# A change to a kernel

A Trainium2 kernel in Tile. Each change is traced through the code before it is run; then its result is given, and at the end why.

## The inputs

From the reference program:

~~~python
D_MODEL = 2048
BATCH = 1
SEQ = 256
DEPTH = 1
N_MIXERS = 2
EXPAND = 2
BRANCH_WIDTH = EXPAND * D_MODEL
SC_WIDTH = 3
LRU_CONV_WIDTH = 4
LRU_HEAD_DIM = 256
LRU_HEADS = BRANCH_WIDTH // LRU_HEAD_DIM
RGLRU_C = 8.0
N_CONV_LAYERS = (DEPTH + 1) // N_MIXERS
N_LRU_LAYERS = DEPTH // N_MIXERS
EPS = 1e-6
kernel_name = "hybrid_shortconv_rglru_adaln"
_drawn_inputs = setup_inputs
def setup_inputs(seed: int = 0) -> dict:
    key = jax.random.key(seed)
    ks = jax.random.split(key, 24)
    D, E, H, Dh = D_MODEL, BRANCH_WIDTH, LRU_HEADS, LRU_HEAD_DIM
    nA, nB = N_CONV_LAYERS, N_LRU_LAYERS
    f32 = jnp.float32
    n = lambda k, shape, s: jax.random.normal(k, shape, f32) * s
    x = jax.random.normal(ks[0], (BATCH, SEQ, D), f32)
    c = jax.random.normal(ks[1], (BATCH, D), f32)
    norm_g = 1.0 + n(ks[2], (DEPTH, D), 0.02)
    ada_w = n(ks[3], (DEPTH, D, 3 * D), 0.5 * D ** -0.5)
    ada_b = n(ks[4], (DEPTH, 3 * D), 0.02)
    sc_w_in = n(ks[5], (nA, D, 4 * E), D ** -0.5)
    sc_conv_w = n(ks[6], (nA, SC_WIDTH, E), SC_WIDTH ** -0.5)
    sc_w_out = n(ks[7], (nA, E, D), E ** -0.5)
    lru_w_in = n(ks[8], (nB, D, 2 * E), D ** -0.5)
    lru_conv_w = n(ks[9], (nB, LRU_CONV_WIDTH, E), LRU_CONV_WIDTH ** -0.5)
    lru_conv_b = n(ks[10], (nB, E), 0.02)
    lru_w_a = n(ks[11], (nB, H, Dh, Dh), Dh ** -0.5)
    lru_b_a = n(ks[12], (nB, H, Dh), 0.02)
    lru_w_x = n(ks[13], (nB, H, Dh, Dh), Dh ** -0.5)
    lru_b_x = n(ks[14], (nB, H, Dh), 0.02)
    a_pow_c = jax.random.uniform(ks[15], (nB, E), f32, minval=0.9, maxval=0.999)
    a0 = a_pow_c ** (1.0 / RGLRU_C)
    lru_lambda = jnp.log(a0) - jnp.log1p(-a0)
    lru_w_out = n(ks[16], (nB, E, D), E ** -0.5)
    final_g = 1.0 + n(ks[17], (D,), 0.02)
    return {
        "x": x, "c": c, "norm_g": norm_g, "ada_w": ada_w, "ada_b": ada_b,
        "sc_w_in": sc_w_in, "sc_conv_w": sc_conv_w, "sc_w_out": sc_w_out,
        "lru_w_in": lru_w_in, "lru_conv_w": lru_conv_w, "lru_conv_b": lru_conv_b,
        "lru_w_a": lru_w_a, "lru_b_a": lru_b_a, "lru_w_x": lru_w_x, "lru_b_x": lru_b_x,
        "lru_lambda": lru_lambda, "lru_w_out": lru_w_out, "final_g": final_g,
    }
def setup_inputs(seed=0):
    import zlib
    import numpy as np
    out = dict(_drawn_inputs(seed))
    spreads = {}
    factors = {'norm_g': 5.944, 'ada_b': 2.767, 'final_g': 2.829}
    for name, (base, spread) in spreads.items():
        noise = np.random.default_rng([zlib.crc32(name.encode()), seed]).standard_normal(out[name].shape)
        drawn = base * np.exp(spread * noise) if base else spread * noise
        out[name] = __import__('jax').numpy.asarray(drawn.astype(out[name].dtype))
    for name, factor in factors.items():
        out[name] = (out[name] * factor).astype(out[name].dtype)
    return out
~~~

## The kernel

This version passes the check below.

~~~python
from contextlib import ExitStack, contextmanager
import concourse.bass as bass
import concourse.tile as tile
from concourse import mybir
from concourse._compat import with_exitstack
from concourse.masks import make_identity
F32 = mybir.dt.float32
F32R = mybir.dt.float32r
AF = mybir.ActivationFunctionType
ALU = mybir.AluOpType
P = 128
D = 2048
E = 4096
T = 256
KT = D // P
NCT = E // P
TT = T // P
EPS = 1e-6
CT = 4
NCH = 4
NS = CT * NCH
ADA = [2] * 8
QUARTERS = (1, 2, 3, 0)
SLOT = 2048
ASLOT = 1024
NSLOT = KT // CT + 4 * NCH
LOAD = 0.19
ALOAD = 1.55
PRODUCTS = 0.343
VBLOCK = 0.143
VPIECE = 1.5
VSUM = 1.22
SBLOCK = 0.119
SCOPY = 1.03
SSEED = 2.05
WLAG = 6.0
ALAG = 9.0
WAHEAD = 14.0
AAHEAD = 6.0
def plan():
    steps, ready = [], [0.0] * ADA[0]
    done = {}
    pieces = [(sum(ADA[:g]), nk, i) for g, nk in enumerate(ADA) if g for i in range(4 * nk)]
    load, pe, dve, act = 0.0, 4.0, 0.0, 0.0
    burst = SLOT // P
    def ada():
        nonlocal load, dve
        k0, nk, i = pieces.pop(0)
        steps.append(("ada", k0, nk, i))
        load = max(load, dve - AAHEAD) + ALOAD
        dve = max(dve, load + 2.0) + VPIECE
        if i == 4 * nk - 1:
            ready.extend([dve + ALAG] * nk)
    def products(n, need):
        nonlocal load, pe, dve, act
        load = max(load, pe - WAHEAD)
        pe = max(pe, need, load + min(n, burst) * LOAD + WLAG) + n * PRODUCTS
        load += n * LOAD
        act = max(act, load + 2.0) + n * SBLOCK
        dve = max(dve, load + 2.0) + n * VBLOCK
    def fill():
        while pieces and max(load, dve - AAHEAD) + ALOAD + burst * LOAD + WLAG < pe:
            ada()
    order = [(ch, q) for ch in range(NCH) for q in QUARTERS]
    new = list(order)
    while new or any(k < KT for k in done.values()):
        fill()
        hi = sum(r <= pe for r in ready)
        if new:
            p = new.pop(0)
            done[p] = 0
        else:
            old = [p for p in order if done[p] < KT]
            p = old[0] if hi == KT else min(old, key=lambda p: done[p])
            while hi == done[p]:
                while len(ready) == hi:
                    ada()
                pe = max(pe, ready[hi])
                hi = sum(r <= pe for r in ready)
        products((hi - done[p]) * CT, ready[hi - 1])
        seed = done[p] > 0 and act < dve
        if done[p] == 0:
            act += SCOPY
        elif seed:
            act += SSEED
        else:
            dve += VSUM
        steps.append(("mm", *p, done[p], hi, seed))
        done[p] = hi
    while pieces:
        ada()
    return steps
@with_exitstack
def short_conv_layer(ctx: ExitStack, tc: tile.TileContext, x, c, norm_g, ada_w, ada_b, w_in, conv_w, w_out, final_g, out):
    nc = tc.nc
    PSUM = bass.MemoryType.PSUM
    line = ctx.enter_context(tc.tile_pool(name="line", bufs=1, side="right"))
    line.tile([P, 56], F32, tag="line", name="line")
    const = ctx.enter_context(tc.tile_pool(name="const", bufs=1))
    const.tile([P, 48], F32, tag="line0", name="line0")
    adap = ctx.enter_context(tc.tile_pool(name="adap", bufs=2))
    adap.tile([P, 24], F32, tag="line1", name="line1", bufs=1)
    wpool = ctx.enter_context(tc.tile_pool(name="wpool", bufs=2))
    psum = ctx.enter_context(tc.tile_pool(name="psum", bufs=3, space=PSUM))
    hpool = ctx.enter_context(tc.tile_pool(name="hpool", bufs=1, side="right"))
    line2 = ctx.enter_context(tc.tile_pool(name="line2", bufs=1, side="right"))
    line2.tile([P, 48], F32, tag="line2", name="line2")
    slots = ctx.enter_context(tc.tile_pool(name="slots", bufs=NSLOT, side="right"))
    def slot(shape, name, dtype=F32):
        return slots.tile(shape, dtype, tag="slot", name=name)
    nth = {"raw": 0, "hi": 0, "lo": 0}
    fourth = {}
    def pad(n, name, pool=wpool):
        pool.tile([P, n], F32, tag=name, name=name, bufs=1)
    def w_tile(kind, name, dtype=F32, i=None):
        if i is None:
            size = 4 if kind in fourth else 3
            i = nth[kind] % size
            nth[kind] = i + 1
        if i == 3:
            return hpool.tile([P, SLOT + 64], dtype, tag=fourth[kind], name=name)[:, 16 : 16 + SLOT]
        return wpool.tile([P, SLOT], dtype, tag=f"{kind}{i}", name=name, bufs=1)
    pad(32, "line4")
    for i in range(3):
        w_tile("lo", "place", i=i)
    pad(32, "line3")
    for kind in ("hi", "raw"):
        for i in range(3):
            w_tile(kind, "place", i=i)
    def raw_tile(name):
        return w_tile("raw", name)
    after = mybir.DependencyInfo(mybir.DependencyClass.NoSync, mybir.DependencyReason.DATA)
    @contextmanager
    def in_order():
        traced = nc.cur_bb.bb.instructions
        n = len(traced)
        yield
        last = {}
        for ins in list(traced[n:]):
            if ins.engine in last:
                tc.add_manual_dep(ins, last[ins.engine], after, reason="in order")
            last[ins.engine] = ins.name
        ended.update(last)
    @contextmanager
    def behind(last):
        traced = nc.cur_bb.bb.instructions
        n = len(traced)
        yield
        for ins in list(traced[n:]):
            if ins.engine in last:
                tc.add_manual_dep(ins, last[ins.engine], after, reason="behind")
    lined_up = {}
    @contextmanager
    def of_kind(letter):
        traced = nc.cur_bb.bb.instructions
        n = len(traced)
        yield
        for ins in list(traced[n:]):
            lined_up.setdefault((ins.engine, letter), []).append(ins)
    def interleave(engine, letters):
        left = {k: iter(v) for (e, k), v in lined_up.items() if e == engine}
        front = None
        for letter in letters:
            ins = next(left[letter])
            if front is not None:
                tc.add_manual_dep(ins, front.name, after, reason="in the order of the letters")
            front = ins
    @contextmanager
    def later(n):
        now = tc.cur_priority
        tc.cur_priority = now + n
        yield
        tc.cur_priority = now
    def first_load(raw, k):
        col = QUARTERS[0] * E
        nc.sync.dma_start(raw[:, k * CT * P : (k + 1) * CT * P], w_in[0, k * P : (k + 1) * P, col : col + CT * P])
    ended = {}
    pinned = ctx.enter_context(ExitStack())
    pinned.enter_context(in_order())
    def rows_tile(name):
        return const.tile([96, P], F32, tag="rows", name=name)
    rows1 = rows_tile("rows1")
    HX = D // 2
    GIVE = 300
    LEAD = 80
    IDLE = (3, 5)
    ON_PE = (1, 11, 13, 15)
    xt = [[slot([P, HX], f"x{t}{dh}") for dh in range(2)] for t in range(TT)]
    nc.scalar.dma_start(rows1[64:80, :], c.rearrange("o (k p) -> (o k) p", p=P))
    for t in range(TT):
        for dh in range(2):
            nc.sync.dma_start(xt[t][dh], x[t * P : (t + 1) * P, dh * HX : (dh + 1) * HX])
    nc.scalar.dma_start(rows1[0:16, :], norm_g.rearrange("o (k p) -> (o k) p", p=P))
    nc.scalar.dma_start(rows1[16:64, :], ada_b.rearrange("o (k p) -> (o k) p", p=P))
    adas = ada_w[0].rearrange("(k p) (s f) -> p k s f", p=P, s=3)
    NK0 = ADA[0]
    first_ada = []
    for n, (j, kk) in enumerate(((0, 4), (4, 4), (8, 4), (12, 2), (14, 1), (15, 1))):
        at = w_tile(("lo", "hi")[n % 2], "at0")[:, : kk * 2 * NK0 * P]
        at = at.rearrange("p (k s f) -> p k s f", k=kk, s=2)
        for i in range(0, kk, 2):
            ks = slice(i, min(i + 2, kk))
            for s in range(2):
                nc.sync.dma_start(at[:, ks, s, :], adas[:, j : j + kk, s, 0 : NK0 * P][:, ks])
        first_ada.extend(at[:, i] for i in range(kk))
    raw0 = raw_tile("raw0")
    for k in range(NK0):
        first_load(raw0, k)
    ident = const.tile([P, P], F32, tag="ident", name="ident")
    make_identity(nc, ident)
    ones = const.tile([P, 1], F32, tag="ones", name="ones")
    nc.vector.memset(ones, 1.0)
    eps_t = const.tile([P, 1], F32, tag="eps", name="eps_t")
    nc.vector.memset(eps_t, EPS)
    vec = const.tile([P, 64], F32, tag="vec", name="vec")
    cw = const.tile([P, 96], F32, tag="cw", name="cw")
    silu_c = const.tile([P, KT], F32, tag="silu", name="silu_c")
    def turn(rows, lo, n, dst):
        tp = psum.tile([P, 512], F32, tag="sm", name="tp_v", bufs=2)[:, : n - lo]
        nc.tensor.transpose(tp, rows[lo:n, :], ident[lo:n, lo:n])
        if dst is not None:
            nc.vector.tensor_copy(dst, tp)
        return tp
    def idle(n):
        for _ in range(n):
            nc.tensor.matmul(tp_idle, ident, ones[:, 0:1].to_broadcast([P, 512]), start=True, stop=True)
    warm = const.tile([P, 1], F32, tag="warm", name="warm")
    tp_idle = psum.tile([P, 512], F32, tag="sm", name="tp_idle", bufs=2)
    silu = nc.scalar.activation(silu_c, turn(rows1, 64, 80, None), AF.Silu)
    root = nc.scalar.activation(warm, eps_t, AF.Sqrt)
    tc.add_manual_dep(root.ins, silu.ins.name, after, reason="one change of table")
    idle(IDLE[0])
    tp_v = turn(rows1, 0, 64, None)
    gT = vec[:, 0:KT]
    bias = vec[:, KT : 3 * KT].rearrange("p (s k) -> p s k", s=2)
    idle(IDLE[1])
    ssq = const.tile([P, 2, TT], F32, tag="ssq", name="ssq")
    rstd = const.tile([P, TT], F32, tag="rstd", name="rstd")
    junk = hpool.tile([P, TT, HX], F32, tag="b0", name="junk")
    for t in range(TT):
        for dh in range(2):
            if t == 0:
                sq = nc.scalar.activation(junk[:, t], xt[t][dh], AF.Square, accum_out=ssq[:, dh, t : t + 1])
                tc.add_manual_dep(sq.ins, root.ins.name, after, reason="one change of table")
            else:
                nc.vector.scalar_tensor_tensor(
                    out=junk[:, t], in0=xt[t][dh], scalar=1.0, in1=xt[t][dh], op0=ALU.mult, op1=ALU.mult,
                    accum_out=ssq[:, dh, t : t + 1],
                )
    nc.vector.tensor_copy(vec, tp_v)
    nc.vector.tensor_scalar_add(bias[:, 1], bias[:, 1], 1.0)
    nc.vector.tensor_tensor(out=rstd, in0=ssq[:, 0, :], in1=ssq[:, 1, :], op=ALU.add)
    nc.scalar.activation(rstd, rstd, AF.Sqrt, bias=eps_t, scale=1.0 / D)
    nc.vector.reciprocal(rstd, rstd)
    hT = [hpool.tile([P, SLOT + 64], F32R, tag=f"b{g}", name="hT") for g in range(3)]
    hT += [hpool.tile([P, 4 * T], F32R, tag=tag, name="hT") for tag in ("b3", "big2")]
    def tokens(k, part):
        g, i = (k // 4, k % 4) if k < 12 else (k // 2 - 3, k % 2)
        o = (2 * i + part) * T
        return hT[g][:, o : o + T]
    hh_ = [tokens(k, 0) for k in range(KT)]
    hl_ = [tokens(k, 1) for k in range(KT)]
    xs = [slot([P, CT, T], f"xs{j}") for j in range(KT // CT)]
    def turn_x(j):
        tp = psum.tile([P, CT, T], F32, tag="mm", name="tp_x")
        for i in range(CT):
            for t in range(TT):
                c0 = (j * CT + i) % 8 * P
                nc.tensor.transpose(tp[:, i, t * P : (t + 1) * P], xt[t][j // 2][:, c0 : c0 + P], ident)
        return tp
    def keep_x(j, tp):
        for i in range(CT):
            k = j * CT + i
            nc.scalar.activation(xs[j][:, i], tp[:, i], AF.Copy, scale=gT[:, k : k + 1])
    mod = const.tile([P, 2, KT], F32, tag="mod", name="mod")
    def add_biases(k0, nk, sums):
        ks = slice(k0, k0 + nk)
        sums = sums.rearrange("p (s k) -> p s k", s=2)
        nc.vector.tensor_tensor(out=mod[:, :, ks], in0=sums, in1=bias[:, :, ks], op=ALU.add)
    def high_tokens(k):
        hf = xs[k // CT][:, k % CT, :]
        nc.scalar.activation(hh_[k], hf, AF.Identity, bias=mod[:, 0, k : k + 1], scale=mod[:, 1, k : k + 1])
    def low_tokens(k):
        hf = xs[k // CT][:, k % CT, :]
        nc.vector.tensor_scalar(
            out=hf, in0=hf, scalar1=mod[:, 1, k : k + 1], scalar2=mod[:, 0, k : k + 1], op0=ALU.mult, op1=ALU.add
        )
        nc.vector.tensor_tensor(out=hl_[k], in0=hf, in1=hh_[k].bitcast(F32), op=ALU.subtract)
    def modulate(k0, nk, sums):
        with of_kind("m"):
            add_biases(k0, nk, sums)
        with of_kind("t"):
            for k in range(k0, k0 + nk):
                high_tokens(k)
                low_tokens(k)
    last_low = [None]
    def hi_tile():
        return w_tile("hi", "hi", F32R)
    def lo_tile(lo_tag="lo"):
        return w_tile(lo_tag, "lo", F32R)
    def split_hi(raw, n, hi=None):
        hi = hi_tile() if hi is None else hi
        nc.scalar.copy(hi[:, :n], raw[:, :n])
        return hi
    def split_lo(raw, n, hi, lo_tag="lo", lo=None):
        lo = lo_tile(lo_tag) if lo is None else lo
        last_low[0] = nc.vector.tensor_tensor(
            out=lo[:, :n], in0=raw[:, :n], in1=hi[:, :n].bitcast(F32), op=ALU.subtract
        )
        return hi, lo
    HALF = SLOT // 2
    other_half = [None]
    def places(n):
        if n <= HALF and other_half[0]:
            tiles, other_half[0] = other_half[0], None
            return [b[:, HALF:SLOT] for b in tiles]
        tiles = raw_tile("raw_s"), hi_tile(), lo_tile()
        other_half[0] = tiles if n <= HALF else None
        return tiles
    def split(raw, n, lo_tag="lo"):
        return split_lo(raw, n, split_hi(raw, n), lo_tag)
    sums0 = psum.tile([P, 512], F32, tag="sm", name="sum0", bufs=2)
    gv0 = adap.tile([P, 2, 2 * P], F32, tag="gv", name="gv0")[:, :, 0 : NK0 * P]
    for dh in range(2):
        for t in range(TT):
            nc.scalar.activation(xt[t][dh], xt[t][dh], AF.Copy, scale=rstd[:, t : t + 1])
    def sum0(k, rows, col, tiles=range(NK0)):
        for o in range(2 * NK0):
            if o % NK0 in tiles:
                nc.tensor.matmul(
                    sums0[:, o * P : (o + 1) * P], rows[:, o // NK0, (o % NK0) * P : (o % NK0 + 1) * P],
                    col.to_broadcast([P, P]),
                    start=k == ON_PE[0] and o == 0, stop=k is None, skip_group_check=True,
                )
    for k in range(KT):
        c_k = silu_c[:, k : k + 1]
        at, gv = first_ada[k], gv0
        if k in ON_PE:
            if k == 11:
                for j in range(3):
                    keep_x(j, turn_x(j))
                tp_3 = turn_x(3)
            sum0(k, at, c_k, (0,) if k == KT - 1 else range(NK0))
            if k < KT - 1:
                continue
            at, gv = at[:, :, P : NK0 * P], gv0[:, :, P : NK0 * P]
        if k == 0:
            nc.vector.tensor_scalar_mul(gv, at, c_k)
        else:
            nc.vector.scalar_tensor_tensor(out=gv, in0=at, scalar=c_k, in1=gv, op0=ALU.mult, op1=ALU.add)
    blocks0 = [raw0[:, k * CT * P : (k + 1) * CT * P] for k in range(NK0)]
    hi0 = []
    def first_bias(k):
        sum0(None, gv0, ones[:, 0:1], (k,))
        both = sums0.rearrange("p (s k f) -> p s k f", s=2, k=NK0)[:, :, k, 0]
        nc.vector.tensor_tensor(out=mod[:, :, k], in0=both, in1=bias[:, :, k], op=ALU.add)
    def first_tokens(k, out):
        nc.scalar.activation(out, xs[0][:, k, :], AF.Identity, bias=mod[:, 0, k : k + 1], scale=mod[:, 1, k : k + 1])
    pieces0 = []
    first_bias(0)
    nc.vector.tensor_scalar(
        out=hh_[0], in0=xs[0][:, 0, :], scalar1=mod[:, 1, 0:1], scalar2=mod[:, 0, 0:1], op0=ALU.mult, op1=ALU.add
    )
    for k in range(NK0):
        hi0.append(split_hi(blocks0[k], CT * P))
        if k:
            first_tokens(k, hh_[k])
        first_tokens(k, xs[0][:, k, :])
        pieces0.append(split_lo(blocks0[k], CT * P, hi0[k]))
        if k + 1 < NK0:
            first_bias(k + 1)
        nc.vector.tensor_tensor(out=hl_[k], in0=xs[0][:, k, :], in1=hh_[k].bitcast(F32), op=ALU.subtract)
    pinned.close()
    def conv(ct, u, cv):
        nc.scalar.activation(u, cv, AF.Copy, scale=cw[:, 64 + ct : 65 + ct])
        nc.vector.scalar_tensor_tensor(
            out=u[:, 1:T], in0=cv[:, 0 : T - 1], scalar=cw[:, 32 + ct : 33 + ct], in1=u[:, 1:T], op0=ALU.mult, op1=ALU.add
        )
        nc.vector.scalar_tensor_tensor(
            out=u[:, 2:T], in0=cv[:, 0 : T - 2], scalar=cw[:, ct : ct + 1], in1=u[:, 2:T], op0=ALU.mult, op1=ALU.add
        )
    def split_y(dst, y):
        nc.scalar.copy(dst[:, :, 0, :], y)
        nc.vector.tensor_tensor(out=dst[:, :, 1, :], in0=y, in1=dst[:, :, 0, :].bitcast(F32), op=ALU.subtract)
    FOLD = 8
    TURNS = (1064, 1300, 1556, 1850)
    acc = {}
    sums = {}
    turns = []
    def ada_piece(k0, nk, piece):
        w = nk * P
        kk = ASLOT // (2 * w)
        if piece == 0:
            sums[k0] = adap.tile([P, 2, 2 * P], F32, tag="gv", name="gv")
        gv = sums[k0][:, :, 0:w]
        j = piece * kk
        at = adap.tile([P, ASLOT], F32, tag="at", name="at", bufs=4)
        at4 = at.rearrange("p (k s f) -> p k s f", k=kk, s=2)
        with of_kind("a"):
            for s in range(2):
                nc.sync.dma_start(at4[:, :, s, :], adas[:, j : j + kk, s, k0 * P : k0 * P + w])
        with later(GIVE), of_kind("s"):
            ada_sums(j, kk, at4, gv)
        if j + kk == KT:
            with later(-LEAD):
                ada_done(k0, nk, gv)
    def ada_sums(j, kk, at4, gv):
        for i in range(kk):
            c_k = silu_c[:, j + i : j + i + 1]
            if j + i == 0:
                with behind(ended):
                    nc.vector.tensor_scalar_mul(gv, at4[:, i], c_k)
            else:
                nc.vector.scalar_tensor_tensor(out=gv, in0=at4[:, i], scalar=c_k, in1=gv, op0=ALU.mult, op1=ALU.add)
    def ada_done(k0, nk, gv):
        tp = psum.tile([P, 4, P], F32, tag="sm", name="tp_g", bufs=2)
        gs = const.tile([P, 4], F32, tag="gs", name="gs", bufs=2)
        if k0 >= FOLD:
            h = P // 2
            nc.gpsimd.dma_start(gv[0:h, 0], gv[h:P, 0], accum_op=ALU.add)
            nc.gpsimd.dma_start(gv[h:P, 1], gv[0:h, 1], accum_op=ALU.add)
            nc.gpsimd.tensor_copy(gv[h:P, 0], gv[h:P, 1])
            turns.append([nc.tensor.transpose(tp[:, k, :], gv[:, 0, k * P : (k + 1) * P], ident) for k in range(nk)])
            halves = tp[:, 0:nk, :].rearrange("p k (s f) -> p s k f", s=2)
        else:
            for o in range(2 * nk):
                nc.tensor.transpose(tp[:, o, :], gv[:, o // nk, (o % nk) * P : (o % nk + 1) * P], ident)
            halves = tp[:, 0 : 2 * nk, :].rearrange("p (s k) f -> p s k f", s=2)
        with of_kind("r"):
            nc.vector.reduce_sum(
                gs[:, 0 : 2 * nk].rearrange("p (s k) -> p s k", s=2), halves, axis=mybir.AxisListType.X
            )
        modulate(k0, nk, gs[:, 0 : 2 * nk])
    opener = [None]
    products = []
    def product(dst, hi, lo, k, i, begins, left, ends):
        w, h = ((hi, hh_), (hi, hl_), (lo, hh_))[i]
        mm = last_mm[0] = nc.tensor.matmul(dst, w, h[k], start=begins and left, stop=ends, skip_group_check=True)
        products.append(mm)
        if begins and left:
            opener[0] = mm
        elif begins:
            tc.add_manual_dep(mm.ins, opener[0].ins.name, after, reason="the bank's flags are cleared first")
    def chunk_products(bank, hi, lo, o0, k, k0, k1, seed=False, late=False, parts=(0, 1, 2)):
        begins = k == k0 and not seed
        terms = [(m, i) for i in (0, 2, 1) for m in range(CT)] if late else [(m, i) for m in range(CT) for i in parts]
        for m, i in terms:
            o = slice(o0 + m * P, o0 + (m + 1) * P)
            product(bank[:, m, :], hi[:, o], lo[:, o], k, i, begins and i == 0, m % 2 == 0, 2 in parts and k == k1 - 1 and (m, i) == terms[-1])
    last_mm = [None]
    def keep(ch, q, k0, bank, seed=False):
        if k0 == 0 or seed:
            if k0 == 0:
                acc[ch, q] = slot([P, CT, T], f"acc{ch}{q}")
            with of_kind("k"):
                nc.scalar.copy(acc[ch, q], bank)
        else:
            with of_kind("v"):
                nc.vector.tensor_tensor(out=acc[ch, q], in0=bank, in1=acc[ch, q], op=ALU.add)
    def part(ch, q, k0, k1, seed):
        col = q * E + ch * CT * P
        step = SLOT // (CT * P)
        first = k0
        bank = psum.tile([P, CT, T], F32, tag="mm", name="mm_s")
        if seed:
            with of_kind("e"):
                nc.scalar.copy(bank, acc[ch, q])
        if pieces0:
            for k in range(NK0):
                chunk_products(bank, *pieces0[k], 0, k, k0, k1, late=True)
            pieces0.clear()
            k0 = NK0
        for s0 in range(k0, k1, step):
            sk = min(step, k1 - s0)
            n = sk * CT * P
            raw, hi, lo = places(n)
            with of_kind("w"):
                nc.sync.dma_start(
                    raw[:, :n].rearrange("p (k f) -> p k f", k=sk),
                    w_in[0, s0 * P : (s0 + sk) * P, col : col + CT * P].rearrange("(k p) f -> p k f", p=P),
                )
            at = len(acc) if k0 == 0 else KT
            with behind(ended if at < 3 else {}):
                with of_kind("h"):
                    halves = 2 if at == 1 else 1
                    for i in range(0, n, n // halves):
                        o = slice(i, i + n // halves)
                        split_hi(raw[:, o], n // halves, hi[:, o])
                with of_kind("l"):
                    split_lo(raw, n, hi, lo=lo)
            for i0 in range(0, sk, 2):
                for parts in ((0, 1), (2,)) if at < KT else ((0, 1, 2),):
                    for i in range(i0, min(i0 + 2, sk)):
                        chunk_products(bank, hi, lo, i * CT * P, s0 + i, k0, k1, seed, parts=parts)
        if len(acc) == 1:
            with behind(ended), of_kind("x"):
                keep_x(3, tp_3)
        keep(ch, q, first, bank, seed)
    ys = []
    def mixed(ch):
        for h in range(0, CT, 2):
            cq, vq, gq, bq = (acc[ch, q][:, h : h + 2, :] for q in QUARTERS)
            nc.vector.tensor_tensor(out=cq, in0=cq, in1=vq, op=ALU.mult)
            nc.scalar.activation(gq, gq, AF.Silu)
            for j in range(2):
                conv(ch * CT + h + j, vq[:, j, :], cq[:, j, :])
            nc.vector.tensor_tensor(out=gq, in0=gq, in1=bq, op=ALU.mult)
            nc.vector.tensor_tensor(out=vq, in0=vq, in1=gq, op=ALU.mult)
            ys.append(slot([P, 2, 2, T], f"y{len(ys)}", F32R))
            split_y(ys[-1], vq)
    LATER = (10, 14)
    whole = [0] * NCH
    for kind, *step in plan():
        if kind == "ada":
            ada_piece(*step)
        else:
            ch, k1 = step[0], step[3]
            part(*step)
            if step[2] == 0 and len(acc) in LATER:
                with tc.issue_after(last_mm[0].ins), behind(ended):
                    if len(acc) == LATER[0]:
                        rows2 = rows_tile("rows2")
                        nc.gpsimd.dma_start(rows2[:, :], conv_w.rearrange("w (k p) -> (w k) p", p=P))
                    else:
                        with of_kind("c"):
                            turn(rows2, 0, 96, cw)
            whole[ch] += k1 == KT
            if k1 == KT and whole[ch] == 4:
                mixed(ch)
    for turned_rows, n in zip(turns, TURNS):
        tc.add_manual_dep(turned_rows[0].ins, products[n].ins.name, after, reason="the folded sums are there")
        tc.add_manual_dep(products[n + 1].ins, turned_rows[-1].ins.name, after, reason="no later")
    for mm, prior in zip(products[TURNS[0] - 96 : TURNS[-1] + 192], products[TURNS[0] - 97 :]):
        tc.add_manual_dep(mm.ins, prior.ins.name, after, reason="in written order")
    interleave(mybir.EngineType.SP, (
        "wwaawaawaawaawwwaaaawwaaaawwaawaawaaaawaawwaawwaaaaaawwaawaaaaaawaawaawaaaawaawaawaaaawaawaawaawaaaa"
        "aawwaaaawaaaawwaaaawaawaaaawwaaaawaawaaaawaawaawaaaawaawaawaa"
    ))
    interleave(nc.vector.engine, (
        "lslsslslsslssllsslssllsssslslsrmslsttttslscsssslllssllssssssvlrmssltttstslssssslsslsslssssrlsmlsttst"
        "tslslsssssslslssslsssslslrmtststtsslslsssslslsssslssrlmssslttstsstlsslsssslsslsslrmssssttlttsslssls"
    ))
    interleave(nc.scalar.engine, (
        "hhhkxxxxhkhkkhkhhkhkhhkkhkhkhttkkhkhehhkhhkekehehkttekhekehkehkehkehkehttkhehkehhkhehkhettkehhkehhke"
        "hhkehtthkehhkehhkttehhkhehkhehhketthhkehhkehhkeh"
    ))
    ys.extend(slot([P, 2, 2, T], f"y{j}", F32R) for j in range(len(ys), NCT // 2))
    gate_slots = [slot([P, 2, 4, P], f"gate{j}", F32R) for j in range(2)]
    zs = [slot([P, 2, 2, T], f"z{j}") for j in range(2)]
    dram = ctx.enter_context(tc.tile_pool(name="dram", bufs=1, space=bass.MemoryType.DRAM))
    gate_row = dram.tile([1, D], F32, tag="gate_row", name="gate_row")
    nc.gpsimd.dma_start(gate_row, ada_b[0:1, 2 * D : 3 * D])
    def gate_columns(c0, n):
        if c0 < D // 2:
            return closing[0][:, D // 2 + c0 : D // 2 + c0 + n]
        flat = gate_slots[0].rearrange("p h s f -> p (h s f)").bitcast(F32)
        return flat[:, c0 % 1024 : c0 % 1024 + n]
    def gate(dc):
        return gate_columns(dc * 512, 512)
    gate_todo = [(dc, j) for dc in range(4) for j in range(0, KT, 2)]
    gacc = [None]
    turned = zs[0][:, 0].rearrange("p a f -> p (a f)")
    def gate_piece():
        if not gate_todo:
            return
        dc, j = gate_todo.pop(0)
        at = adap.tile([P, ASLOT], F32, tag="at", name="at_g", bufs=4)
        at3 = at.rearrange("p (k f) -> p k f", k=2)
        with later(GIVE):
            gate_sums(dc, j, at3)
    def gate_sums(dc, j, at3):
        nc.sync.dma_start(at3, adas[:, j : j + 2, 2, dc * 512 : (dc + 1) * 512])
        if j == 0:
            gacc[0] = adap.tile([P, 512], F32, tag="gv", name="gacc")
        ga = gacc[0]
        for i in range(2):
            s = silu_c[:, j + i : j + i + 1]
            if j + i == 0:
                nc.vector.tensor_scalar_mul(ga, at3[:, i, :], s)
            else:
                nc.vector.scalar_tensor_tensor(out=ga, in0=at3[:, i, :], scalar=s, in1=ga, op0=ALU.mult, op1=ALU.add)
        if j + 2 == KT:
            away = 64
            while away:
                nc.gpsimd.dma_start(turned[0 : P - away], ga[away:P])
                nc.gpsimd.dma_start(turned[P - away : P], ga[0:away])
                nc.gpsimd.tensor_tensor(out=ga, in0=ga, in1=turned, op=ALU.add)
                away //= 2
            nc.gpsimd.dma_start(gate_row[0:1, dc * 512 : (dc + 1) * 512], ga[0:1], accum_op=ALU.add)
    KP = 8
    EP = 4
    W = 512
    SEVEN = range(8, 16)
    SEVEN_2 = range(10, 16)
    forms = {}
    ended_silu = [None]
    def token_forms(pair, u):
        sums = zs[0][:, 1].rearrange("p a (b f) -> p (a b) f", f=P)
        a11, a12 = u[:, 0, 0:P], u[:, 1, 0:P]
        a21, a22 = u[:, 0, P:T], u[:, 1, P:T]
        s1n, s2, s3, s4 = (sums[:, j] for j in range(4))
        nc.vector.scalar_tensor_tensor(out=s1n, in0=a21, scalar=-1.0, in1=a22, op0=ALU.mult, op1=ALU.subtract)
        nc.vector.scalar_tensor_tensor(out=s2, in0=s1n, scalar=-1.0, in1=a11, op0=ALU.mult, op1=ALU.subtract)
        nc.vector.tensor_tensor(out=s3, in0=a11, in1=a21, op=ALU.subtract)
        nc.vector.tensor_tensor(out=s4, in0=a12, in1=s2, op=ALU.subtract)
        if pair < 10:
            form = gate_slots[pair - 8]
            hi, lo = form[:, 0], form[:, 1]
        elif pair < 14:
            form = adap.tile([P, ASLOT], F32R, tag="at", name="form", bufs=4).rearrange("p (h s f) -> p h s f", h=2, f=P)
            hi, lo = form[:, 0], form[:, 1]
        elif pair == 14:
            hi, lo = (adap.tile([P, 512], F32R, tag="gv", name="form_g").rearrange("p (s f) -> p s f", f=P) for _ in range(2))
        else:
            form = hpool.tile([P, 2, 4, P], F32R, tag="big2", name="form_h")
            hi, lo = form[:, 0], form[:, 1]
        forms[pair] = hi, lo
        nc.scalar.copy(hi, sums)
        nc.vector.tensor_tensor(out=lo, in0=sums, in1=hi.bitcast(F32), op=ALU.subtract)
    def load_o(raw, e0, ne, c0, n):
        nc.sync.dma_start(
            raw.rearrange("p (k f) -> p k f", k=ne),
            w_out[0, e0 * P : (e0 + ne) * P, c0 : c0 + n].rearrange("(k p) f -> p k f", p=P),
        )
    LAST = (2, 3)
    EARLY = {32 + 4 * i: j for i, j in enumerate(range(10, 16))}
    EARLY.update({55: "gate", 56: ("gated", LAST[0]), 60: ("gated", LAST[1])})
    made = {}
    to_store = []
    passed = [0]
    last_load = [None]
    def sums_of(b, s):
        yield nc.vector.tensor_tensor(
            out=s[:, 0:2], in0=b[:, 1:3], in1=b[:, 0:1].to_broadcast([P, 2, W]), op=ALU.subtract
        )
        yield nc.vector.tensor_tensor(out=s[:, 2], in0=b[:, 2], in1=s[:, 0], op=ALU.add)
        yield nc.vector.tensor_tensor(out=s[:, 3], in0=b[:, 3], in1=s[:, 2], op=ALU.subtract)
    def early_weights():
        while to_store:
            unit, sums = to_store.pop()
            made[unit] = dram.tile([P, SLOT], F32, tag=f"made{len(made)}", name="made")
            nc.scalar.dma_start(made[unit], sums)
        unit = EARLY.get(passed[0])
        passed[0] += 1
        if unit is None:
            return
        if unit == "gate":
            load = nc.sync.dma_start(turned, gate_row[0:1, 3 * W : 4 * W].partition_broadcast(P))
            tc.add_manual_dep(load.ins, last_load[0].ins.name, after, reason="the gate is done by then")
            return
        raw, sums = raw_tile("raw_u"), w_tile("lo", "sums_u")
        blocks, out = (v.rearrange("p (b f) -> p b f", f=W) for v in (raw, sums))
        if not isinstance(unit, int):
            load_o(raw, unit[1] * EP, EP, 3 * W, W)
            nc.vector.tensor_tensor(out=out, in0=blocks, in1=turned.unsqueeze(1).to_broadcast([P, EP, W]), op=ALU.mult)
        else:
            load_o(raw, 2 * unit, 2, 2 * W, 2 * W)
            list(sums_of(blocks, out))
        to_store.append((unit, sums))
    for ct in range(NS, NCT, 2):
        for q in QUARTERS:
            bank = psum.tile([P, CT, T], F32, tag="mm", name="mm_b")[:, 0:2]
            col = q * E + ct * P
            for kp in range(0, KT, KP):
                raw = raw_tile("raw")
                last_load[0] = nc.sync.dma_start(
                    raw.rearrange("p (k f) -> p k f", k=KP),
                    w_in[0, kp * P : (kp + KP) * P, col : col + 2 * P].rearrange("(k p) f -> p k f", p=P),
                )
                hi, lo = split(raw, SLOT)
                for m in range(2):
                    for i in range(KP):
                        k = kp + i
                        o = slice((i * 2 + m) * P, (i * 2 + m + 1) * P)
                        for j in range(3):
                            product(bank[:, m, :], hi[:, o], lo[:, o], k, j, k == 0 and j == 0, m == 0, k == KT - 1 and j == 2)
                gate_piece()
                early_weights()
            z = zs[q // 2][:, q % 2]
            if q == 1:
                nc.scalar.copy(z, bank)
                zc = z
            elif q == 2:
                nc.vector.tensor_tensor(out=zc, in0=bank, in1=zc, op=ALU.mult)
                for j in range(2):
                    conv(ct + j, z[:, j, :], zc[:, j, :])
                u = z
            elif q == 3:
                ended_silu[0] = nc.scalar.activation(z, bank, AF.Silu)
                nc.vector.tensor_tensor(out=u, in0=u, in1=z, op=ALU.mult)
            else:
                nc.vector.tensor_tensor(out=u, in0=bank, in1=u, op=ALU.mult)
                split_y(ys[ct // 2], u)
                if ct // 2 in SEVEN:
                    token_forms(ct // 2, u)
    early_weights()
    while gate_todo:
        gate_piece()
    HD = D // 2
    xh = []
    def xr(t, c0, n):
        return xh[c0 // HD][:, t, c0 % HD : c0 % HD + n]
    def load_x(h):
        xh.append(hpool.tile([P, TT, HD], F32, tag=f"b{h}", name="xr"))
        for t in range(TT):
            nc.sync.dma_start(xh[h][:, t], x[t * P : (t + 1) * P, h * HD : (h + 1) * HD])
    u2 = hpool.tile([P, W], F32, tag="b3", name="u2")
    closing = []
    def load_broadcast(c, src):
        nc.sync.dma_start(closing[0][:, c : c + HD], src.partition_broadcast(P))
    def load_fg(h):
        load_broadcast(h * HD, final_g.rearrange("(o d) -> o d", o=1)[:, h * HD : (h + 1) * HD])
    ends = [z.rearrange("p a b f -> p (a b f)").rearrange("p (h f) -> p h f", h=2) for z in zs]
    def load_ends(n):
        if n == AT_END - 3:
            fourth.clear()
        elif n == AT_END:
            load_x(0)
            closing.append(hpool.tile([P, D], F32, tag="b2", name="closing"))
            load_fg(0)
            load_broadcast(HD, gate_row[0:1, 0:HD])
            fourth["lo"] = "b1"
    fourth.update({"lo": "b0", "hi": "b1", "raw": "b2"})
    last_silu = ended_silu[0]
    warm2 = const.tile([P, 1], F32, tag="fs", name="warm2", bufs=2)
    early = nc.scalar.activation(warm2, eps_t, AF.Sqrt)
    tc.add_manual_dep(early.ins, last_silu.ins.name, after, reason="the table of roots is there at the end")
    AT_END = 13
    fsq = const.tile([P, TT, 3], F32, tag="fsq", name="fsq")
    part_sum = const.tile([P, TT], F32, tag="part_sum", name="part_sum")
    def y_parts(ct, t):
        return [ys[ct // 2][:, ct % 2, h, t * P : (t + 1) * P] for h in range(2)]
    def triple(dst, y, hi, lo, opens=False, ends=False):
        for i, (a, b) in enumerate(((0, hi), (0, lo), (1, hi))):
            nc.tensor.matmul(dst, y[a], b, start=opens and i == 0, stop=ends and i == 2, skip_group_check=True)
    def residual(t, c0, n, src, pr):
        r = xr(t, c0, n)
        nc.vector.tensor_tensor(out=pr, in0=src, in1=gate_columns(c0, n), op=ALU.mult)
        nc.vector.tensor_tensor(out=r, in0=r, in1=pr, op=ALU.add)
    def weighted(t, c0, n, pr, at):
        r = xr(t, c0, n)
        nc.scalar.activation(pr, r, AF.Square, scale=D**-0.5, accum_out=fsq[:, t, at : at + 1])
        nc.vector.tensor_tensor(out=r, in0=r, in1=closing[0][:, c0 : c0 + n], op=ALU.mult)
    def seven(j, raw, sums, ready, bank, p1, p6, p75, opens, last):
        hi, lo = hi_tile(), lo_tile("raw")
        b, s, bh, bl = (v.rearrange("p (b f) -> p b f", f=W) for v in (raw, sums, hi, lo))
        steps = [] if ready else sums_of(b, s)
        all_sums = last_low[0]
        for i, step in enumerate(steps):
            if i == 0:
                tc.add_manual_dep(step.ins, last_low[0].ins.name, after, reason="the pair in front comes first")
                nc.scalar.copy(bh[:, 1:4], b[:, 1:4])
            all_sums = step
        if ready:
            nc.scalar.copy(bh[:, 1:4], b[:, 1:4])
        low = nc.vector.tensor_tensor(out=bl[:, 1:4], in0=b[:, 1:4], in1=bh[:, 1:4].bitcast(F32), op=ALU.subtract)
        tc.add_manual_dep(low.ins, all_sums.ins.name, after, reason="the sums' cast runs beside the low part")
        sh, sl = (v.rearrange("p (b f) -> p b f", f=W) for v in split(sums, SLOT, "raw"))
        def f(i):
            return [forms[j][h][:, i] for h in range(2)]
        triple(p1, y_parts(2 * j, 0), bh[:, 1], bl[:, 1], opens, last)
        triple(bank(0, 1), y_parts(2 * j + 1, 0), bh[:, 3], bl[:, 3])
        triple(bank(0, 0), f(3), bh[:, 2], bl[:, 2])
        triple(p75[:, 0], f(2), sh[:, 1], sl[:, 1], opens, last)
        triple(p75[:, 1], f(0), sh[:, 0], sl[:, 0], opens, last)
        triple(p6, f(1), sh[:, 2], sl[:, 2], opens, last)
        triple(bank(1, 1), y_parts(2 * j + 1, 1), sh[:, 3], sl[:, 3])
    def gather(p1, p6, p75):
        add = lambda out, a, b: nc.vector.tensor_tensor(out=out, in0=a, in1=b, op=ALU.add)
        nc.scalar.copy(ends[0][:, 1], p1)
        add(u2, p6, ends[0][:, 1])
        add(ends[1][:, 1], p75[:, 0], u2)
        add(ends[0][:, 0], p75[:, 1], u2)
        add(ends[1][:, 0], p75[:, 1], ends[1][:, 1])
    def columns(c0, order, sevens, bank, p1, p6, p75, whole, loads=None):
        for n, j in enumerate(order):
            raw = w_tile("raw" if n == 0 and c0 == 0 else "lo", "raw_o")
            ready = c0 > 0 and j in made
            if ready:
                blocks = raw.rearrange("p (b f) -> p b f", f=W)
                e = 2 * j * P
                nc.sync.dma_start(blocks[:, 1], w_out[0, e : e + P, c0 + W : c0 + 2 * W])
                nc.sync.dma_start(blocks[:, 2:4].rearrange("p b f -> p (b f)"), w_out[0, e + P : e + 2 * P, c0 : c0 + 2 * W])
            else:
                load_o(raw, 2 * j, 2, c0, 2 * W)
            if loads:
                loads(n)
            if j in sevens:
                sums = w_tile("lo", "sums_o")
                if ready:
                    nc.sync.dma_start(sums, made[j])
                seven(j, raw, sums, ready, bank, p1, p6, p75, j == sevens[0], j == sevens[-1])
                if j == sevens[-1]:
                    gather(p1, p6, p75)
                continue
            hi, lo = split(raw, SLOT, "raw")
            places = [(t, k, d) for t in range(TT) for k in range(2) for d in range(2)]
            if n == 0 and c0:
                places.sort(key=lambda p: p[2])
            for t, k, d in places:
                o = slice((k * 2 + d) * W, (k * 2 + d + 1) * W)
                triple(
                    bank(t, d), y_parts(2 * j + k, t), hi[:, o], lo[:, o],
                    n == 0 and k == 0, j == order[-1] and k == 1 and (whole or d == 1),
                )
    def extra_banks():
        return [psum.tile([P, W], F32, tag="sm", name="mm_1", bufs=2) for _ in range(2)]
    def wide_bank(name):
        return psum.tile([P, 2, W], F32, tag="mm", name=name)
    p75 = wide_bank("mm_7")
    wide = [wide_bank("mm_w") for _ in range(TT)]
    columns(
        0, (0, 1, 8, 2, 9, 3, 10, 4, 11, 5, 12, 13, 6, 14, 15, 7), SEVEN,
        lambda t, d: wide[t][:, d], *extra_banks(), p75, True, load_ends,
    )
    for t in range(TT):
        c = ends[t].rearrange("p h f -> p (h f)")
        nc.vector.tensor_tensor(out=c, in0=wide[t].rearrange("p h f -> p (h f)"), in1=c, op=ALU.add)
    for t in range(TT):
        c = ends[t].rearrange("p h f -> p (h f)")
        with later(350):
            residual(t, 0, 2 * W, c, c)
            weighted(t, 0, 2 * W, c, 0)
    def finish(t):
        fs = const.tile([P, 1], F32, tag="fs", name="fs", bufs=2)
        nc.scalar.activation(fs, fsq[:, t, 2:3], AF.Sqrt, bias=part_sum[:, t : t + 1])
        nc.vector.reciprocal(fs, fs)
        for c0, n, vector in ((0, 512, True), (512, 512, False), (1536, 512, True), (1024, 512, False)):
            dd = slice(c0, c0 + n)
            r = xr(t, c0, n)
            if c0 == 1536:
                nc.vector.scalar_tensor_tensor(out=r, in0=po[t], scalar=fs, in1=closing[0][:, dd], op0=ALU.mult, op1=ALU.mult)
            elif vector:
                nc.vector.tensor_scalar_mul(r, r, fs)
            else:
                nc.scalar.activation(r, r, AF.Copy, scale=fs)
            nc.sync.dma_start(out[t * P : (t + 1) * P, dd], r)
    def load_last(n):
        if n == AT_X - 3:
            fourth.clear()
        elif n == AT_X:
            load_x(1)
            nc.sync.dma_start(gate_columns(HD, HD), gate_row[0:1, HD:D].partition_broadcast(P))
            load_fg(1)
    AT_X = 8
    halves = [wide_bank("mm_o") for _ in range(2)]
    p75 = wide_bank("mm_7")
    po = extra_banks()
    columns(
        2 * W, (0, 1, 10, 2, 11, 3, 12, 13, 8, 14, 15, 9), SEVEN_2,
        lambda t, d: halves[d][:, t], *po, p75, False, load_last,
    )
    def out_mm(bank, t, ep, hi, lo):
        for i in range(EP):
            o = slice(i * W, (i + 1) * W)
            triple(bank, y_parts(ep * EP + i, t), hi[:, o], lo[:, o], False, ep == LAST[-1] and i == EP - 1)
    for ep in LAST:
        raw = w_tile("lo", "raw_o")
        load_o(raw, ep * EP, EP, 2 * W, W)
        hi, lo = split(raw, SLOT, "raw")
        for t in range(TT):
            out_mm(halves[0][:, t], t, ep, hi, lo)
    def move(t):
        c = ends[t][:, 1]
        nc.vector.tensor_tensor(out=c, in0=halves[1][:, t], in1=c, op=ALU.add)
        nc.vector.tensor_tensor(out=c, in0=c, in1=gate(3), op=ALU.mult)
        nc.vector.tensor_tensor(out=c, in0=c, in1=xr(t, 3 * W, W), op=ALU.add)
        nc.scalar.copy(po[t], c)
    def gated_piece(ep):
        raw = w_tile("lo", "raw_o")
        nc.sync.dma_start(raw, made["gated", ep])
        return raw
    def third(t):
        c = ends[t][:, 0]
        nc.vector.tensor_tensor(out=c, in0=halves[0][:, t], in1=c, op=ALU.add)
        residual(t, 2 * W, W, c, c)
    def third_weighted(t):
        weighted(t, 2 * W, W, ends[t][:, 0], 1)
        ps = part_sum[:, t : t + 1]
        nc.vector.reduce_sum(ps, fsq[:, t, 0:2], axis=mybir.AxisListType.X)
        nc.vector.tensor_scalar_add(ps, ps, EPS)
    with in_order():
        late = []
        for t, ep in enumerate(LAST):
            raw = gated_piece(ep)
            hi = split_hi(raw, SLOT)
            move(t)
            late.append((ep, *split_lo(raw, SLOT, hi, "raw")))
        for ep, hi, lo in late:
            out_mm(po[0], 0, ep, hi, lo)
        third(0)
        third_weighted(0)
        third(1)
        for t in range(TT):
            nc.scalar.activation(ends[t][:, 1], po[t], AF.Square, scale=D**-0.5, accum_out=fsq[:, t, 2:3])
            finish(t)
            if t == 0:
                third_weighted(1)
                for ep, hi, lo in late:
                    out_mm(po[1], 1, ep, hi, lo)
_INS = ["x", "c", "norm_g", "ada_w", "ada_b", "sc_w_in", "sc_conv_w", "sc_w_out", "final_g"]
def kernel(**inputs):
    import numpy as _np
    import concourse.bacc as _bacc
    from concourse.bass_utils import run_bass_kernel_spmd as _run
    nc = _bacc.Bacc("TRN2", target_bir_lowering=False, num_devices=1)
    arrays, args = {}, []
    for name in _INS:
        a = _np.ascontiguousarray(inputs[name])
        if name in ("x", "sc_conv_w"):
            a = a.reshape(a.shape[1:])
        arrays[f"in_{name}_dram"] = a
        args.append(nc.dram_tensor(f"in_{name}_dram", a.shape, mybir.dt.from_np(a.dtype), kind="ExternalInput").ap())
    args.append(nc.dram_tensor("out_0_dram", (T, D), F32, kind="ExternalOutput").ap())
    with tile.TileContext(nc, schedule_with_timeline_sim=True) as tc:
        short_conv_layer(tc, *args)
    r = _run(nc, [arrays], core_ids=[0])
    return r.results[0]["out_0_dram"].reshape(1, T, D)
~~~

## The check

Each version is built for the chip and then run in the instruction-level simulator with its race detector on. The run must end, and the outputs must be finite and agree with the reference within bounds. A version can fail by a data race, a semaphore race, a deadlock, NaN or inf, wrong values, a read of memory that it has not written, or a refusal by the build. The simulator fills memory that was never written with NaN and refuses most reads of bytes that still belong to an earlier tile. Tile gives a tile its slot at its first write; tiles of one tag take their slots in the order in which the code first writes them, while other ready work may be reordered; a deadlock over slots is found when the kernel is built.

## Change 1, to the kernel above

~~~diff
--- before.py
+++ after.py
@@ -591,7 +591,7 @@
     EP = 4
     W = 512
     SEVEN = range(8, 16)
-    SEVEN_2 = range(10, 16)
+    SEVEN_2 = range(9, 16)
     forms = {}
     ended_silu = [None]
     def token_forms(pair, u):
@@ -847,7 +847,7 @@
     p75 = wide_bank("mm_7")
     po = extra_banks()
     columns(
-        2 * W, (0, 1, 10, 2, 11, 3, 12, 13, 8, 14, 15, 9), SEVEN_2,
+        2 * W, (0, 10, 1, 11, 2, 9, 3, 12, 13, 8, 14, 15), SEVEN_2,
         lambda t, d: halves[d][:, t], *po, p75, False, load_last,
     )
     def out_mm(bank, t, ep, hi, lo):
~~~

### Trace

1. The diff, hunk by hunk.
 - Hunk 1: `SEVEN_2 = range(9, 16)`. Pair 9 joins the second pass's `sevens`, so `sevens[0]` goes from 10 to 9 and `sevens[-1]` stays 15. It touches `forms[9]`, the "lo", "hi" and "raw" tags, and the PSUM tiles `po` (tag "sm"), `p75` and `halves` (tag "mm").
 - Hunk 2: the order becomes `(0, 10, 1, 11, 2, 9, 3, 12, 13, 8, 14, 15)`, still 12 entries. Pair 9 moves from n=11 to n=5, and `order[-1]` goes from 9 to 15.

2. Does every pair still occur once? Entries 0,1,2,3,8,9 and 10..15 are all there. Pairs 4..7 are channel tiles 8..15. `LAST = (2, 3)` with `EP = 4` covers tiles 8..15, so coverage is unchanged.

3. Who writes `forms[9]`? `token_forms` runs for every `ct // 2 in SEVEN`, range(8,16), and pair 9 takes `form = gate_slots[pair - 8]`, which is `gate_slots[1]`. `gate_columns` overwrites only `gate_slots[0]`, pair 8's form, and pair 8 stays outside `SEVEN_2`. So `forms[9]` is intact and closes on `flat = gate_slots[0]...`.

4. Are the weight sums of pair 9 made? `EARLY` makes `range(10, 16)`, so `j in made` is false for 9 and `ready` is False. `load_o(raw, 18, 2, 1024, 1024)` fills all four blocks. `sums_of(b, s)` then writes s[0:2], s[2] and s[3] before `split(sums, SLOT, "raw")`. No unwritten read.

5. Slots: pair 9 takes two "lo", two "hi" and two "raw" tiles, each kind having at least three. `fourth.clear()` falls at n=5, after pair 9's first "lo" tile is taken; the next index is computed modulo 3 and stays valid. `load_x(1)` at n=8 takes "b1" after any earlier user is released. The dependency of the first sum step on `last_low[0]` points back to pair 2's low part, and the `low` dependency points to the sums, so no cycle appears.

6. Opening of `halves`: `n == 0 and k == 0` at pair 0 gives start=True for `halves[d][:, t]`, four separate 2 KiB banks. Pair 10 at n=1 adds to three of them through `bank(...)` with `opens` False. Correct.

7. Opening of `po[0]`, `po[1]`, `p75[:, 0]` and `p75[:, 1]`: the call is `seven(j, ..., j == sevens[0], j == sevens[-1])`, and `triple` uses `start=opens and i == 0`. By hand:
 - n=1, j=10: 10 == 9 is false, so all triples have start=False, in banks where nothing of this tile has been written.
 - n=3, j=11: start=False again, adding.
 - n=5, j=9: opens is True, so the first matmul into each of the four banks has start=True.
 - n=7, 8, 10, 11 (j=12, 13, 14, 15): accumulate.
 Before the change, 10 was both `sevens[0]` and the first seven in the order; in the first pass 8 is both as well.

8. What does the late start do? The Trainium skill's PSUM page says that `first_mm` clears the written bits over the bank and quadrants and overwrites its output. Each output is 128 partitions by 512 fp32 columns, a whole bank. So the partial sums of pairs 10 and 11 in P1, P6, P5 and P7 are replaced by pair 9's first product. Could a reordering save them? TensorE completes matmuls in program order, and same-bank writes are kept as written. The loss stands on every schedule.

9. Is it felt in the output? `gather` builds all of `ends[0]` and `ends[1]` from `p1`, `p6` and `p75`. `move` and `third` add `ends` to `halves`, giving columns 1024..2047. The direct products of pairs 10 and 11 stay in `halves` while their shared products are missing. That drops 512 of the 4096 contraction rows from parts of the identity, far beyond rounding.

10. Could the start=False writes at n=1 fail earlier? The bits there were set by prior tiles, so pair 10 adds onto stale finite sums of the earlier "sm" and "mm" tiles. Whether the simulator counts that accumulation as a refused read is not shown. The stale values themselves vanish at pair 9's overwrite, so no NaN follows.

11. Stop flags: `j == order[-1] and k == 1` is never reached for `halves[1]`, since 15 goes to `seven` and `continue`. Is that refused? `chunk_products` stops only its last term, at m=3, while `keep` also reads the bank holding m=0 and 1, and `last_mm` has no effect on the chip. With `skip_group_check=True` no failure follows.

12. Weighing: the certain fault is the start flag at pair 9, sixth in the order, discarding pairs 10 and 11 on every schedule. A refusal over stale PSUM data at pair 10 is possible but less supported. The forecast is finite, wrong outputs in the second half of the columns.

Verdict before the run: it gives wrong values (chance of passing: 2 in 100).

### Result

The version read memory that it had not written, or went out of bounds.

~~~text
RuntimeError: Attempt to read data for psum tensor mm_1_8973 (id: 113) accessed memory that's potentially conflicting with
  - mm_1_8427 (line 807, id: 108)
~~~

## Trying a fix

Steps 7 and 10 already found it: pair 10 adds at n=1 with `start=False`, as `sevens[0]` is 9. `mm_1_8973` is likely the second pass's `po[0]`, still holding bytes of `mm_1_8427`. Sorting `sevens` by `order` mends opening and closing together.

~~~diff
--- before.py
+++ after.py
@@ -774,4 +774,5 @@
         add(ends[1][:, 0], p75[:, 1], ends[1][:, 1])
     def columns(c0, order, sevens, bank, p1, p6, p75, whole, loads=None):
+        sevens = [j for j in order if j in sevens]
         for n, j in enumerate(order):
             raw = w_tile("raw" if n == 0 and c0 == 0 else "lo", "raw_o")
~~~

The list becomes 10, 11, 9, 12, 13, 14, 15, so pair 10 opens all four shared banks and pair 15 still calls `gather`. The first pass keeps 8 and 15 at its ends. No tile is added. The remaining risk is a hidden fault in the new order: pair 9 taking its sums right after `fourth.clear()`, or `halves[1]` without a stop flag. Both look harmless by the code, so a pass is likely. Chance of passing: 88 in 100.

The patched version passed the check.

The run confirms that opening each shared bank at the first seven-product pair in the order removes the refusal, and that the feared faults around `fourth.clear()` and `halves[1]` do not show; the patched version was not run on a chip. The patch cures the fault and gives up nothing: both hunks stay and no ordering is added. The closing half of the rebinding changes nothing here, since 15 was already last.

## Why change 1 failed

The rule comes from the check, which refuses most reads of bytes that still belong to an earlier tile, and from the Trainium skill's PSUM page: a matmul without `first_mm` adds where the written bit is set. Before the change 8 and 10 were each both first in `sevens` and first met in the order, so every shared bank was opened before anything was added to it.

By that page a chip would be harmed too: pair 10 would add to stale sums, and pair 9's start=True would then overwrite all four shared banks and lose pairs 10 and 11 (not run).

The trace in hindsight. Steps 7 and 8 found the faulty flag, but step 10 misjudged its first consequence. It said "Whether the simulator counts that accumulation as a refused read is not shown". The check's text says that most reads of an earlier tile's bytes are refused, and the PSUM page makes an add onto set bits depend on old data. Step 10 itself had the bits set by prior tiles, so the refusal at n=1 precedes pair 9's overwrite at n=5 and any output comparison. Step 12 ranked the later event first.

Step 12 also confined the damage to "the second half of the columns". `fsq[:, t, 1]` and `fsq[:, t, 2]` feed `fs`, and `finish` multiplies every column by it, so the first half would be rescaled too.

Step 11's missing stop for `halves[1]` remains in the patched version, whose order also ends in 15. It passed the simulator, and the PSUM page separately says that `last_mm` has no observable effect.

To carry over. When an accumulation order or its set of members changes, check that the start flag falls on the first matmul actually issued into each bank of each new PSUM tile, unless the bank was seeded on purpose, as `nc.scalar.copy(bank, acc[ch, q])` does in `part`. If it falls later and the bank still holds an earlier tile's bytes with the written bits set, this check can refuse the accumulate before the wrong sums are compared.
